# Two conditioned layers of feed-forward, attention and convolution blocks

A Trainium2 kernel in raw Bass, and a series of changes to it. Each change is traced through the code, then its result is given.

The sync queue streams weights into two-slot buffers, the scalar engine rounds each slot to a high part, the vector engine subtracts to get the low part, and the tensor engine forms each product with these weights from three matmuls into PSUM banks. Conditioning columns come in 36 units of two halves: a half is scaled by `c_act` and summed over four steps counted on `ada_step`, then the tensor engine reduces the sum across partitions and counts it on `ada_red`. The first four units run before the first block and use four `start_slots`: the two halves of `ada_raw` and the still unused `xs` and `probs`. In these units the vector engine sums the first half into `ada_sum`, the tensor engine accumulates the second half directly in `acc[n]` and adds the reduced sum, and `keep_mod` adds the bias columns and writes the result into `mod`. Counting semaphores alone order the engines and the DMA queues.

## The inputs

The reference program's inputs, by name, type and shape:

~~~text
x: float32 [1, 256, 1024]
c: float32 [1, 1024]
positions: int32 [1, 256]
norm_gain: float32 [2, 3, 1024]
w_ada: float32 [2, 1024, 9216]
b_ada: float32 [2, 9216]
w_ffn_up: float32 [2, 2, 1024, 5632]
w_ffn_down: float32 [2, 2, 2816, 1024]
attn_w_qkv: float32 [1, 1024, 1536]
attn_b_qkv: float32 [1, 1536]
attn_q_gain: float32 [1, 64]
attn_k_gain: float32 [1, 64]
attn_sinks: float32 [1, 16]
attn_w_o: float32 [1, 1024, 1024]
attn_b_o: float32 [1, 1024]
conv_w_in: float32 [1, 1024, 3072]
conv_w: float32 [1, 3, 1024]
conv_w_out: float32 [1, 1024, 1024]
~~~

## The kernel

This version passes the check below. Parts that the changes do not touch are left out, as marked.

~~~python
from contextlib import ExitStack
import math
import numpy as np
import concourse.bass as bass
from concourse import mybir
from concourse.alu_op_type import AluOpType as ALU
F32 = mybir.dt.float32
F32R = mybir.dt.float32r
I32 = mybir.dt.int32
ACT = mybir.ActivationFunctionType
AX = mybir.AxisListType
P = 128
D = 1024
T = 256
KC = D // P
FF = 2816
NF = FF // P
HEADS, KV, HD = 16, 4, 64
GROUP = HEADS // KV
HALF = HD // 2
EPS = 1e-6
N_ADA = 9
UP = 2 * KC * P
DN = D
AW = 512
AC = AW // P
KH = KC // 2
ADA_UNITS = 2 * N_ADA * D // AW
N_ADA_START = 2 * D // AW
MASKED = -3.0e38
FFN0, ATTN, FFN1, FFN2, CONV, FFN3 = range(6)
UPS = [NF, 6, NF, NF, 12, NF]
DOWNS = [NF, KC, NF, NF, KC, NF]
U0 = [sum(UPS[:n]) for n in range(6)]
D0 = [sum(DOWNS[:n]) for n in range(6)]
N_UP, N_DOWN = sum(UPS), sum(DOWNS)
FFN_NUMBER = {FFN0: 0, FFN1: 1, FFN2: 2, FFN3: 3}
ADA_OF = {FFN0: (N_ADA_START, NF // 2)}
ADA_ATTN = N_ADA_START + NF // 2
# ... lines 40 to 42 left out
COLS = {}
# ... lines 44 to 49 left out
N_COLS = _at
S_COLS = 3 * P
def build(nc, x_t, cols_d, pos_d, bv_d, ident_d, ones_d, heads_d, mask_d, w_ada, w_up, w_down, w_qkv, w_o,
# ... lines 53 to 55 left out
    def first_row(ph):
        return FFN_NUMBER[ph] * NF if ph in FFN_NUMBER else 0
    with ExitStack() as ctx:
        def sb(name, shape, dt=F32):
            return ctx.enter_context(nc.sbuf_tensor(name, shape, dt))
        def sem(name):
            return ctx.enter_context(nc.semaphore(name))
# ... lines 63 to 121 left out
        acc = [ctx.enter_context(nc.psum_tensor(f"acc{n}", [P, 2 * T], F32)) for n in range(4)]
        pair = [ctx.enter_context(nc.psum_tensor(f"pair{n}", [P, 2 * T], F32)) for n in range(2)]
        stat = ctx.enter_context(nc.psum_tensor("stat", [P, 2 * T], F32))
        aux = ctx.enter_context(nc.psum_tensor("aux", [P, 2 * T], F32))
# ... lines 126 to 137 left out
        c_done = sem("c_done")
        ada_step = sem("ada_step")
        ada_red = sem("ada_red")
        ada_fin = sem("ada_fin")
        x_done, sq_done, mean_done, rstd_done = sem("x_done"), sem("sq_done"), sem("mean_done"), sem("rstd_done")
# ... lines 143 to 147 left out
            "biased", "squared", "head_mean", "head_rstd", "rope_step", "rot_done"))
        v_done, scored, masked, soft_step, exp_done, norm_done = (sem(n) for n in (
            "v_done", "scored", "masked", "soft_step", "exp_done", "norm_done"))
        shift_done, pt_ready, pt_done, pv_done, of_done, oh_done, ol_done = (sem(n) for n in (
            "shift_done", "pt_ready", "pt_done", "pv_done", "of_done", "oh_done", "ol_done"))
        cv_c, cv_in, cv_step, cv_pad = sem("cv_c"), sem("cv_in"), sem("cv_step"), sem("cv_pad")
        def col(name, a=0, n=None):
            lo, hi = COLS[name]
            return cols[:, lo + a:hi if n is None else lo + a + n]
        def mod_cols(layer, v):
            at = (layer * N_ADA + v) * KC
            return mod[:, at:at + KC]
        N_CONST_DMAS = 4
        start_slots = [(ada_raw[:, 0, :], ada_in[0]), (ada_raw[:, 1, :], ada_in[1]),
                       (xs[:, :, :].rearrange("p k t -> p (k t)"), start_in[0]),
                       (probs[:, :, :, :].rearrange("p a g n -> p (a g n)")[:, 0:KH * AW], start_in[1])]
        norm_of = {FFN0: (0, 0), ATTN: (0, 1), FFN1: (0, 2), FFN2: (1, 0), CONV: (1, 1), FFN3: (1, 2)}
        block = ctx.enter_context(nc.Block())
        def ada_bank(n):
            return acc[n] if isinstance(n, int) and n < N_ADA_START else aux
        @block.sync
        def _(sp):
            def load_up(ph, f, s):
                n = U0[ph] + f
                if not isinstance(n, int) or n >= 2:
                    sp.wait_ge(up_lo_done, n - 1)
                sp.dma_start(up_raw[:, s, :],
                             up_of[ph][bass.ds(first_row(ph) + f, 1), :, :].rearrange("a p n -> p (a n)")
                             ).then_inc(up_in[s], 16)
            def load_down(ph, f, s):
                n = D0[ph] + f
                if not isinstance(n, int) or n >= 2:
                    sp.wait_ge(dn_lo_done, n - 1)
                sp.dma_start(dn_raw[:, s, :],
                             down_of[ph][bass.ds(first_row(ph) + f, 1), :, :].rearrange("a p n -> p (a n)")
                             ).then_inc(dn_in[s], 16)
            def load_start(h):
                slot, landed = start_slots[h % 4]
                if h >= 4:
                    if h % 2:
                        sp.wait_ge(ada_red, (h - 4) // 2 + 1)
                    else:
                        sp.wait_ge(ada_step, 4 * (h - 4) + 2 * KH)
                sp.dma_start(slot, w_ada[h, :, :]).then_inc(landed, 16)
            sp.dma_start(cols[:, :], cols_d).then_inc(cols_in, 16)
            sp.dma_start(pos[:, :], pos_d.partition_broadcast(P)).then_inc(pos_in, 16)
            for h in range(4):
                load_start(h)
            sp.dma_start(x[:, :, :], x_t.rearrange("(k p) t -> p k t", p=P)).then_inc(x_in, 16)
            sp.dma_start(mean_w[:, :], ones_d).then_inc(mean_w_in, 16)
            for h in range(4, 2 * N_ADA_START):
                load_start(h)
            load_up(FFN0, 0, 0)
            load_up(FFN0, 1, 1)
            load_down(FFN0, 0, 0)
            sp.dma_start(bv[:, :], bv_d.partition_broadcast(P)).then_inc(consts_in, 16)
            sp.dma_start(ident[:, :], ident_d).then_inc(consts_in, 16)
            sp.dma_start(head_w[:, :], heads_d).then_inc(consts_in, 16)
            sp.dma_start(mask[:, :], mask_d).then_inc(consts_in, 16)
            def ffn_loads(ph, ups_there=False):
                if not ups_there:
                    load_up(ph, 0, 0)
                    load_up(ph, 1, 1)
                if ph != FFN0:
                    load_down(ph, 0, 0)
                with sp.Fori(1, NF // 2) as i:
                    load_up(ph, 2 * i, 0)
                    load_down(ph, 2 * i - 1, 1)
                    load_up(ph, 2 * i + 1, 1)
                    load_down(ph, 2 * i, 0)
                load_down(ph, NF - 1, 1)
            ffn_loads(FFN0, ups_there=True)
            for kind, n in (("u", 0), ("d", 0), ("u", 1), ("u", 2), ("d", 1), ("u", 3), ("d", 2), ("u", 4),
                            ("u", 5), ("d", 3), ("next", 0), ("next", 1), ("d", 4), ("d", 5), ("d", 6), ("d", 7)):
                if kind == "next":
                    load_up(FFN1, n, n)
                else:
                    (load_up if kind == "u" else load_down)(ATTN, n, n % 2)
            ffn_loads(FFN1, ups_there=True)
            ffn_loads(FFN2)
            for i in range(4):
# ... lines 229 to 236 left out
            for j in range(KC):
                sp.wait_ge(x_done, 6 * KC + j + 1 - KC)
                sp.dma_start(out_t[j * P:(j + 1) * P, :], x[:, j, :]).then_inc(stored, 16)
            sp.wait_ge(stored, 16 * KC)
        @block.scalar
        def _(act):
            def round_up(n, s):
                if isinstance(n, int) and n >= N_UP:
                    return
                act.wait_ge(up_in[s], 8 * (n - s) + 16)
                if not isinstance(n, int) or n >= 2:
                    act.wait_ge(up_done, n - 1)
                nc.scalar.activation(up_hi[:, s, :], up_raw[:, s, :], ACT.Copy).then_inc(up_hi_done, 1)
            def round_down(n, s):
                if isinstance(n, int) and n >= N_DOWN:
                    return
                act.wait_ge(dn_in[s], 8 * (n - s) + 16)
                if not isinstance(n, int) or n >= 2:
                    act.wait_ge(dn_done, n - 1)
                nc.scalar.activation(dn_hi[:, s, :], dn_raw[:, s, :], ACT.Copy).then_inc(dn_hi_done, 1)
            def load_table(function):
                nc.scalar.activation(table[:, :], col("eps"), function)
            def load_half(n, s):
                if isinstance(n, int) and n >= ADA_UNITS:
                    return
                if isinstance(n, int) and n == N_ADA_START:
                    act.wait_ge(ada_red, 3)
                else:
                    act.wait_ge(ada_step, 8 * n + 4 * s - 4)
                act.dma_start(ada_raw[:, s, :],
                              w_ada[bass.ds(2 * n + s, 1), :, :].rearrange("a p n -> p (a n)")
                              ).then_inc(ada_in[s], 16)
            def squares(ph):
                load_table(ACT.Ln)
                for j in range(KC):
                    if ph == FFN0:
                        if j == 0:
                            act.wait_ge(x_in, 16)
                    else:
                        act.wait_ge(x_done, (ph - 1) * KC + j + 1)
                    nc.scalar.activation(sq[:, j, :], x[:, j, :], ACT.Square).then_inc(sq_done, 1)
            def scale(ph):
                act.wait_ge(mean_done, ph + 1)
                nc.scalar.activation(ln_ms[:, :], stat[:, 0:T], ACT.Ln, bias=col("eps")).then_inc(ln_done, 1)
                act.wait_ge(ln_done, ph + 1)
                nc.scalar.activation(rstd[:, :], ln_ms[:, :], ACT.Exp, scale=-0.5).then_inc(rstd_done, 1)
            def shifted(ph):
                layer, sub = norm_of[ph]
                shift = mod_cols(layer, 3 * sub)
                for j in range(KC):
                    act.wait_ge(xs_done, ph * KC + j + 1)
                    nc.scalar.activation(h_hi[:, j, :], xs[:, j, :], ACT.Identity,
                                         bias=shift[:, j:j + 1]).then_inc(hh_done, 1)
                if ph in FFN_NUMBER:
                    load_table(ACT.Silu)
            def norm(ph):
                squares(ph)
                scale(ph)
                shifted(ph)
            def hidden(ph, f, s):
                g = FFN_NUMBER[ph] * NF + f
                act.wait_ge(up_done, U0[ph] + f + 1)
                nc.scalar.activation(gate_s[:, s, :], pair[s][:, 0:T], ACT.Silu).then_inc(gate_done, 1)
                if not isinstance(f, int) or f >= 2:
                    act.wait_ge(dn_done, D0[ph] + f - 1)
                act.wait_ge(prod_done, g + 1)
                nc.scalar.activation(a_hi[:, s, :], prod[:, s, :], ACT.Copy).then_inc(ah_done, 1)
            def ffn(ph):
                first, count = ADA_OF[ph]
                def period(f, s, n):
                    hidden(ph, f, s)
                    round_up(U0[ph] + f + 2, s)
                    round_down(D0[ph] + f + 1, 1 - s)
                    if n is not None:
                        load_half(n + 1, s)
                last = NF // 2 - 1
                if ph != FFN0:
                    norm(ph)
                if ph == FFN2:
                    round_down(D0[ph], 0)
                    load_half(first, 1)
                stop = min(last, count - 1) if count else last
                period(0, 0, first if count else None)
                period(1, 1, first if count else None)
                with act.Fori(1, stop) as i:
                    period(2 * i, 0, first + i if count else None)
                    period(2 * i + 1, 1, first + i if count else None)
                for i in range(stop, last):
                    period(2 * i, 0, first + i if i < count else None)
                    period(2 * i + 1, 1, first + i if i < count else None)
                period(NF - 2, 0, first + last if count > last else None)
                hidden(ph, NF - 1, 1)
                round_up(U0[ph] + NF + 1, 1)
            act.wait_ge(cols_in, 16)
            nc.scalar.activation(c_act[:, :], col("c"), ACT.Silu).then_inc(c_done, 1)
            act.wait_ge(tab_step, 8)
            for t in range(2):
# ... lines 334 to 345 left out
            def bias_square(n, b):
                act.wait_ge(up_done, U0[ATTN] + (1 if n == 0 else n + 2))
                if n >= 1:
                    act.wait_ge(rope_step, 5 * n)
                for t in range(2):
                    ins = nc.scalar.activation(qk_t[:, t * T:(t + 1) * T], pair[(0 if n == 0 else n + 1) % 2][:, t * T:(t + 1) * T],
                                               ACT.Identity, bias=b[:, t:t + 1]).then_inc(biased, 1)
                act.wait_ge(biased, 2 * n + 2)
                nc.scalar.activation(qk_sq[:, :], qk_t[:, :], ACT.Square).then_inc(squared, 1)
            def head_scale(n):
                act.wait_ge(head_mean, n + 1)
                nc.scalar.activation(qk_r[:, :], stat[:, 0:T], ACT.Ln, bias=col("eps")).then_inc(head_rstd, 1)
                act.wait_ge(head_rstd, 2 * n + 1)
                nc.scalar.activation(qk_r[:, :], qk_r[:, :], ACT.Exp, scale=-0.5).then_inc(head_rstd, 1)
            def exps(r):
                act.wait_ge(soft_step, 5 * r + 5)
                s = r % 2
                for b in range(2):
                    for g in range(KV):
                        e = probs[:, s, g, 0:P] if b == 0 else probs[:, s, g, P:S_COLS]
                        nc.scalar.activation(e, e, ACT.Exp, bias=nm_col[:, s, b * KV + g:b * KV + g + 1],
                                             accum_out=su_col[:, s, b * KV + g:b * KV + g + 1]).then_inc(exp_done, 1)
                nc.scalar.activation(es_col[:, s, :], sd_col[:, s, :], ACT.Exp).then_inc(exp_done, 1)
            def outputs(r):
                for g in range(KV):
                    n = KV * r + g
                    act.wait_ge(pt_ready, n + 1)
                    if n >= 2:
                        act.wait_ge(pv_done, n - 1)
                    nc.scalar.activation(p_t[:, g % 2, :], acc[2 + g % 2][:, 0:S_COLS], ACT.Copy).then_inc(pt_done, 1)
                    if g % 2:
                        t = 2 * r + g // 2
# ... lines 378 to 409 left out
            for i in range(KC // 2):
                for s in range(2):
# ... lines 412 to 414 left out
                    round_up(U0[CONV] + u + 2, u % 2)
                    if s == 0 and i:
                        round_down(D0[CONV] + 2 * i - 1, 1)
                for s in range(2):
                    act.wait_ge(cv_step, 10 * i + 2 * s + 8)
                    if s == 0 and i:
                        act.wait_ge(dn_done, D0[CONV] + 2 * i)
                    nc.scalar.activation(a_hi[:, s, :], cv_y[:, s, :], ACT.Copy).then_inc(ah_done, 1)
# ... lines 423 to 429 left out
        def _(dve):
            def rest_up(n, s):
                if isinstance(n, int) and n >= N_UP:
                    return
                dve.wait_ge(up_hi_done, n + 1)
                nc.vector.tensor_tensor(up_lo[:, s, :], up_raw[:, s, :], up_hi[:, s, :].bitcast(F32),
                                        ALU.subtract).then_inc(up_lo_done, 1)
            def rest_down(n, s):
                if isinstance(n, int) and n >= N_DOWN:
                    return
                dve.wait_ge(dn_hi_done, n + 1)
                nc.vector.tensor_tensor(dn_lo[:, s, :], dn_raw[:, s, :], dn_hi[:, s, :].bitcast(F32),
                                        ALU.subtract).then_inc(dn_lo_done, 1)
            def keep_mod(n):
                dve.wait_ge(ada_red, n + 1)
                nc.vector.tensor_tensor(mod[:, bass.ds(AC * n, AC)], ada_bank(n)[:, 0:AC],
                                        cols[:, bass.ds(COLS["b_ada"][0] + AC * n, AC)],
                                        ALU.add).then_inc(ada_fin, 1)
            def ada_half(n, s, keep=True):
                if s == 0 and keep:
                    keep_mod(n - 1)
                slot = ada_raw[:, s, :]
                if isinstance(n, int) and n < N_ADA_START:
                    slot, landed = start_slots[2 * n % 4]
                    dve.wait_ge(landed, 16 * (n // 2 + 1))
                else:
                    dve.wait_ge(ada_in[s], 16 * (n - 1))
                for k in range(KH):
                    w = slot[:, k * AW:(k + 1) * AW]
                    c = c_act[:, s * KH + k:s * KH + k + 1]
                    if s == 0 and k == 0:
                        nc.vector.tensor_scalar(ada_sum[:, :], w, c, None, ALU.mult).then_inc(ada_step, 1)
                    else:
                        dve.wait_ge(ada_step, 8 * n + 4 * s + k)
                        whole = isinstance(n, int) and n < N_ADA_START and k == KH - 1
                        nc.vector.scalar_tensor_tensor(out=ada_sum[:, :], in0=w, scalar=c, in1=ada_sum[:, :],
                                                       op0=ALU.mult, op1=ALU.add).then_inc(ada_step, 1 + KH * whole)
            small = [0]
            def column(ins):
                ins.then_inc(col_step, 1)
                small[0] += 1
                dve.wait_ge(col_step, small[0])
            def prepare(ph, units):
                layer, sub = norm_of[ph]
                dve.wait_ge(ada_fin, units)
                column(nc.vector.scalar_tensor_tensor(
                    out=a_col[:, :], in0=mod_cols(layer, 3 * sub + 1), scalar=1.0,
                    in1=col("gain", (3 * layer + sub) * KC, KC), op0=ALU.add, op1=ALU.mult))
            def add_output(ph):
                layer, sub = norm_of[ph]
                column(nc.vector.tensor_scalar(g_col[:, :], mod_cols(layer, 3 * sub + 2),
                                               0.5 if ph in FFN_NUMBER else 1.0, None, ALU.mult))
                for j in range(KC):
                    if j % 2 == 0 and j < KC - 2:
                        dve.wait_ge(bank_done, 3 * ph + j // 2 + 1)
                    elif j == KC - 2:
                        dve.wait_ge(dn_done, D0[ph] + DOWNS[ph])
                    nc.vector.scalar_tensor_tensor(out=x[:, j, :], in0=acc[j // 2][:, (j % 2) * T:(j % 2 + 1) * T],
                                                   scalar=g_col[:, j:j + 1], in1=x[:, j, :],
                                                   op0=ALU.mult, op1=ALU.add).then_inc(x_done, 1)
            def norm(ph):
                dve.wait_ge(rstd_done, ph + 1)
                layer, sub = norm_of[ph]
                shift = mod_cols(layer, 3 * sub)
                def rest(j):
                    dve.wait_ge(hh_done, ph * KC + j + 1)
                    nc.vector.scalar_tensor_tensor(out=h_lo[:, j, :], in0=xs[:, j, :], scalar=shift[:, j:j + 1],
                                                   in1=h_hi[:, j, :].bitcast(F32), op0=ALU.add,
                                                   op1=ALU.subtract).then_inc(h_done, 1)
                for j in range(KC):
                    nc.vector.scalar_tensor_tensor(out=xs[:, j, :], in0=x[:, j, :], scalar=a_col[:, j:j + 1],
                                                   in1=rstd[:, :], op0=ALU.mult, op1=ALU.mult).then_inc(xs_done, 1)
                    if j >= 2:
                        rest(j - 2)
                rest(KC - 2)
                rest(KC - 1)
            def hidden(ph, f, s):
                g = FFN_NUMBER[ph] * NF + f
                dve.wait_ge(gate_done, g + 1)
                nc.vector.tensor_tensor(prod[:, s, :], gate_s[:, s, :], pair[s][:, T:2 * T], ALU.mult).then_inc(prod_done, 1)
                dve.wait_ge(ah_done, AH0[ph] + f + 1)
                nc.vector.tensor_tensor(a_lo[:, s, :], prod[:, s, :], a_hi[:, s, :].bitcast(F32),
                                        ALU.subtract).then_inc(al_done, 1)
            def ffn(ph, rest_first):
                first, count = ADA_OF[ph]
                if ph != FFN0:
                    norm(ph)
                if rest_first:
                    rest_down(D0[ph], 0)
                if PENDING_HALF[ph] is not None:
                    ada_half(PENDING_HALF[ph], 1)
                def period(f, s, n, keep=True):
                    hidden(ph, f, s)
                    if n is not None:
                        ada_half(n, s, keep)
                    rest_up(U0[ph] + f + 2, s)
                    rest_down(D0[ph] + f + 1, 1 - s)
                last = NF // 2 - 1
                period(0, 0, first if count else None, KEEP_FIRST[ph])
                period(1, 1, first if count else None)
                with dve.Fori(1, min(last, count) if count else last) as i:
                    period(2 * i, 0, first + i if count else None)
                    period(2 * i + 1, 1, first + i if count else None)
                if count and count < last:
                    period(2 * count, 0, None)
                    keep_mod(first + count - 1)
                    period(2 * count + 1, 1, None)
                    for f in range(2 * count + 2, 2 * last):
                        period(f, f % 2, None)
                period(NF - 2, 0, first + last if count > last else None)
                hidden(ph, NF - 1, 1)
                add_output(ph)
                rest_up(U0[ph] + NF + 1, 1)
            PENDING_HALF = {ph: None for ph in ADA_OF}
            PENDING_HALF[FFN2] = ADA_OF[FFN1][0] + NF // 2 - 1
            KEEP_FIRST = {FFN0: False, FFN1: False, FFN2: True, FFN3: False}
            nc.vector.memset(ones_c[:, :], 1.0).then_inc(cv_pad, 1)
            nc.vector.memset(cv_u[:, :, 0:2], 0.0).then_inc(cv_pad, 1)
            dve.wait_ge(cols_in, 16)
# ... lines 549 to 553 left out
            magic = 1.5 * 2 ** 23
            steps = [0]
            def angle(ins):
                ins.then_inc(tab_step, 1)
                steps[0] += 1
                dve.wait_ge(tab_step, steps[0])
            angle(nc.vector.tensor_scalar(ang[:, 0, :], pos[:, :], col("inv_freq"), None, ALU.mult))
            angle(nc.vector.tensor_scalar(ang[:, 1, :], ang[:, 0, :], 1 / two_pi, magic, ALU.mult, ALU.add))
            angle(nc.vector.tensor_scalar(ang[:, 1, :], ang[:, 1, :], magic, None, ALU.subtract))
            for part in (part1, part2, part3):
                angle(nc.vector.scalar_tensor_tensor(out=ang[:, 0, :], in0=ang[:, 1, :], scalar=-part, in1=ang[:, 0, :],
                                                     op0=ALU.mult, op1=ALU.add))
            pi = float(np.nextafter(np.float32(math.pi), np.float32(0)))
            angle(nc.vector.tensor_scalar(ang[:, 0, :], ang[:, 0, :], pi, -pi, ALU.min, ALU.max))
            angle(nc.vector.scalar_tensor_tensor(out=ang[:, 1, :], in0=ang[:, 0, :], scalar=-1.0, in1=ang[:, 0, :],
                                                 op0=ALU.mult, op1=ALU.max))
            dve.wait_ge(c_done, 1)
            for n in range(N_ADA_START):
                if n:
                    dve.wait_ge(ada_red, n)
                ada_half(n, 0, keep=False)
            for n in range(N_ADA_START):
                keep_mod(n)
            rest_up(0, 0)
            prepare(FFN0, N_ADA_START)
            norm(FFN0)
            rest_up(1, 1)
            rest_down(0, 0)
            ffn(FFN0, False)
            rope = [0]
            def rotate(n, gain, dst):
                def step(ins):
                    ins.then_inc(rope_step, 1)
                    rope[0] += 1
                dve.wait_ge(head_rstd, 2 * n + 2)
                for t in range(2):
                    step(nc.vector.scalar_tensor_tensor(out=qk_n[:, t * T:(t + 1) * T], in0=qk_t[:, t * T:(t + 1) * T],
                                                        scalar=gain[:, t:t + 1], in1=qk_r[:, :],
                                                        op0=ALU.mult, op1=ALU.mult))
                dve.wait_ge(rope_step, rope[0])
                step(nc.vector.tensor_tensor(qk_c[:, :], qk_n[:, :], cos2[:, :], ALU.mult))
                step(nc.vector.tensor_tensor(qk_s[:, :], qk_n[:, :], sin2[:, :], ALU.mult))
                dve.wait_ge(rope_step, rope[0])
                step(nc.vector.tensor_tensor(dst[:, 0:T], qk_c[:, 0:T], qk_s[:, T:2 * T], ALU.subtract))
                nc.vector.tensor_tensor(dst[:, T:2 * T], qk_c[:, T:2 * T], qk_s[:, 0:T], ALU.add).then_inc(rot_done, 1)
            def softmax_columns(r):
                s = r % 2
                for g in range(KV):
                    dve.wait_ge(scored, KV * r + g + 1)
                    nc.vector.scalar_tensor_tensor(out=probs[:, s, g, :], in0=acc[g % 2][:, 0:S_COLS], scalar=HD ** -0.5,
                                                   in1=mask[:, :], op0=ALU.mult, op1=ALU.add).then_inc(masked, 1)
                dve.wait_ge(masked, KV * r + KV)
                nc.vector.tensor_reduce(m_col[:, s, 0:KV], probs[:, s, :, 0:P], AX.X, ALU.max).then_inc(soft_step, 1)
# ... lines 607 to 610 left out
                dve.wait_ge(soft_step, 5 * r + 3)
                nc.vector.tensor_scalar(nm_col[:, s, :], m_col[:, s, :], -1.0, None, ALU.mult).then_inc(soft_step, 1)
                nc.vector.tensor_tensor(sd_col[:, s, :], sink, m_col[:, s, :], ALU.subtract).then_inc(soft_step, 1)
            def normalise(r):
                s = r % 2
                dve.wait_ge(exp_done, 9 * r + 9)
                column(nc.vector.tensor_tensor(de_col[:, s, :], su_col[:, s, :], es_col[:, s, :], ALU.add))
                column(nc.vector.reciprocal(ri_col[:, s, :], de_col[:, s, :]))
                for g in range(KV):
                    for b in range(2):
                        e = probs[:, s, g, 0:P] if b == 0 else probs[:, s, g, P:S_COLS]
                        nc.vector.tensor_scalar(e, e, ri_col[:, s, b * KV + g:b * KV + g + 1], None,
                                                ALU.mult).then_inc(norm_done, 1)
            def rest_outputs(r):
                for t in (2 * r, 2 * r + 1):
                    dve.wait_ge(oh_done, t + 1)
                    nc.vector.tensor_tensor(o_lo[:, t, :], o_f[:, t, :], o_hi[:, t, :].bitcast(F32),
                                            ALU.subtract).then_inc(ol_done, 1)
# ... lines 629 to 635 left out
            for b in range(2):
                nc.vector.tensor_tensor(v_sb[:, b, :], pair[1][:, b * T:(b + 1) * T], bv[:, :], ALU.add).then_inc(v_done, 1)
            rest_up(U0[ATTN] + 3, 1)
            rotate(0, col("k_gain"), k_rot)
# ... lines 640 to 668 left out
            for i in range(KC // 2):
                def conv(s):
# ... lines 671 to 674 left out
                    nc.vector.tensor_tensor(u[:, 2:2 + T], gate_s[:, s, :], pair[(3 * i + s) % 2][:, T:2 * T],
                                            ALU.mult).then_inc(cv_in, 1)
                    dve.wait_ge(cv_in, j + 1)
                    for w in range(3):
                        tap = col("conv_w", w * KC + j, 1)
                        if w == 0:
                            nc.vector.tensor_scalar(prod[:, s, :], u[:, 0:T], tap, None, ALU.mult).then_inc(cv_step, 1)
                        else:
                            dve.wait_ge(cv_step, n0[0])
                            nc.vector.scalar_tensor_tensor(out=prod[:, s, :], in0=u[:, w:w + T], scalar=tap,
                                                           in1=prod[:, s, :], op0=ALU.mult, op1=ALU.add).then_inc(cv_step, 1)
                        n0[0] += 1
                n0 = [10 * i]
# ... lines 688 to 695 left out
                for s in range(2):
                    nc.vector.tensor_tensor(cv_y[:, s, :], prod[:, s, :], pair[(3 * i + 2) % 2][:, s * T:(s + 1) * T],
                                            ALU.mult).then_inc(cv_step, 2)
                    n0[0] += 2
                for s in range(2):
# ... lines 701 to 712 left out
        def _(pe):
            def three(out, w_hi, w_lo, m_hi, m_lo, start, stop):
                nc.tensor.matmul(out, w_hi, m_hi, start=start, stop=False, skip_group_check=True)
                nc.tensor.matmul(out, w_hi, m_lo, start=False, stop=False, skip_group_check=True)
                return nc.tensor.matmul(out, w_lo, m_hi, start=False, stop=stop, skip_group_check=True)
            def up(ph, f, s, first=False):
                pe.wait_ge(up_lo_done, U0[ph] + f + 1)
                for k in range(KC):
                    if first:
                        pe.wait_ge(h_done, ph * KC + k + 1)
                    for c in range(2):
                        at = (2 * k + c) * P
                        ins = three(pair[s][:, c * T:(c + 1) * T], up_hi[:, s, at:at + P], up_lo[:, s, at:at + P],
                                    h_hi[:, k, :], h_lo[:, k, :], k == 0 and c == 0, k == KC - 1)
                ins.then_inc(up_done, 1)
            def down(n, s, m_hi, m_lo, first=False, last=False):
                pe.wait_ge(dn_lo_done, n + 1)
                for j in range(KC):
                    ins = three(acc[j // 2][:, (j % 2) * T:(j % 2 + 1) * T], dn_hi[:, s, j * P:(j + 1) * P],
                                dn_lo[:, s, j * P:(j + 1) * P], m_hi, m_lo, first and j % 2 == 0, last)
                    if last and j % 2 and j < KC - 1:
                        ins.then_inc(bank_done, 1)
                ins.then_inc(dn_done, 1)
            def norm(ph):
                for j in range(KC):
                    pe.wait_ge(sq_done, ph * KC + j + 1)
                    ins = nc.tensor.matmul(stat[:, 0:T], mean_w[:, :], sq[:, j, :], start=j == 0, stop=j == KC - 1)
                ins.then_inc(mean_done, 1)
            def ada_reduce(n):
                pe.wait_ge(ada_step, 8 * n + 8)
                if not isinstance(n, int) or n >= 1:
                    pe.wait_ge(ada_fin, n)
                for c in range(AC):
                    ins = nc.tensor.matmul(aux[:, c:c + 1], ada_sum[:, c * P:(c + 1) * P], ones_c[:, :],
                                           start=True, stop=True)
                ins.then_inc(ada_red, 1)
            def ada_start(n):
                slot, landed = start_slots[(2 * n + 1) % 4]
                pe.wait_ge(landed, 16 * (n // 2 + 1))
                for k in range(KH):
                    for c in range(AC):
                        nc.tensor.matmul(acc[n][:, c:c + 1], slot[:, k * AW + c * P:k * AW + (c + 1) * P],
                                         c_act[:, KH + k:KH + k + 1], start=k == 0 and c == 0, stop=False,
                                         skip_group_check=True)
                pe.wait_ge(ada_step, 8 * n + 8)
                for c in range(AC):
                    ins = nc.tensor.matmul(acc[n][:, c:c + 1], ada_sum[:, c * P:(c + 1) * P], ones_c[:, :],
                                           start=False, stop=True, skip_group_check=True)
                ins.then_inc(ada_red, 1)
            def ffn(ph, reduce_first):
                first, count = ADA_OF[ph]
                def up_f(f, s):
                    if not isinstance(f, int) or f >= 2:
                        pe.wait_ge(prod_done, FFN_NUMBER[ph] * NF + f - 1)
                    up(ph, f, s, isinstance(f, int) and f == 0)
                def down_f(f, s, **kw):
                    pe.wait_ge(al_done, AH0[ph] + f + 1)
                    down(D0[ph] + f, s, a_hi[:, s, :], a_lo[:, s, :], **kw)
                if ph != FFN0:
                    norm(ph)
                up_f(0, 0)
                if reduce_first:
                    ada_reduce(first - 1)
                up_f(1, 1)
                down_f(0, 0, first=True)
                last = NF // 2 - 1
                def body(i, reduce):
                    up_f(2 * i, 0)
                    if reduce:
                        ada_reduce(first + i - 1)
                    down_f(2 * i - 1, 1)
                    up_f(2 * i + 1, 1)
                    down_f(2 * i, 0)
                stop = min(last, count) if count else last
                with pe.Fori(1, stop) as i:
                    body(i, count > 0)
                for i in range(stop, last):
                    body(i, i == count)
                up_f(NF - 2, 0)
                if count > last:
                    ada_reduce(first + last - 1)
                down_f(NF - 3, 1)
                up_f(NF - 1, 1)
                down_f(NF - 2, 0)
                down_f(NF - 1, 1, last=True)
# ... lines 798 to 806 left out
            def head_norm(n):
                pe.wait_ge(squared, n + 1)
                if n:
                    pe.wait_ge(head_rstd, 2 * n - 1)
                for t in range(2):
                    ins = nc.tensor.matmul(stat[:, 0:T], head_w[:, :], qk_sq[:, t * T:(t + 1) * T],
                                           start=t == 0, stop=t == 1)
                ins.then_inc(head_mean, 1)
            def scores(r):
                pe.wait_ge(rot_done, r + 2)
                q = q_rot[:, r % 2, :]
                for g in range(KV):
# ... lines 819 to 821 left out
                    for b in range(2):
                        out = acc[g % 2][:, b * P:S_COLS if b else P]
                        for t in range(2):
                            ins = nc.tensor.matmul(out, q[rows, t * T + b * P:t * T + (b + 1) * P],
                                                   k_rot[rows, t * T:t * T + (b + 1) * P],
                                                   start=t == 0, stop=t == 1)
                    ins.then_inc(scored, 1)
            def turn(r, g):
                n = KV * r + g
                pe.wait_ge(norm_done, 2 * n + 2)
                if n >= 2:
                    pe.wait_ge(pt_done, n - 1)
                for c in range(3):
                    ins = nc.tensor.transpose(acc[2 + g % 2][:, c * P:(c + 1) * P],
                                              probs[:, r % 2, g, c * P:(c + 1) * P], ident[:, :])
                ins.then_inc(pt_ready, 1)
            def weigh(r, g):
                n = KV * r + g
# ... lines 840 to 846 left out
                for b, c, start, stop in ((0, 0, True, True), (0, 1, True, False), (1, 2, False, True)):
                    q = 0 if c == 0 else P
                    ins = nc.tensor.matmul(aux[rows, q:q + P], v_sb[:, b, g * HD:(g + 1) * HD],
                                           p_t[:, g % 2, c * P:(c + 1) * P], start=start, stop=stop)
                ins.then_inc(pv_done, 1)
            def heads(r):
                turn(r, 0)
                for g in range(KV):
                    if g + 1 < KV:
                        turn(r, g + 1)
                    weigh(r, g)
# ... lines 858 to 860 left out
            for b in range(2):
                for k in range(KC):
# ... lines 863 to 869 left out
                    ins = nc.tensor.matmul(out, h_hi[:, k, blk], up_lo[:, 1, at:at + T], start=False, stop=k == KC - 1,
                                           skip_group_check=True)
            ins.then_inc(up_done, 1)
            ada_reduce(ADA_ATTN - 1)
            head_norm(0)
# ... lines 875 to 900 left out
            def down_pair(i):
                for s in range(2):
                    t = 2 * i + s
                    pe.wait_ge(al_done, AH0[CONV] + t + 1)
                    down(D0[CONV] + t, s, a_hi[:, s, :], a_lo[:, s, :], first=t == 0, last=t == KC - 1)
# ... lines 906 to 920 left out
def kernel(x, c, positions, norm_gain, w_ada, b_ada, w_ffn_up, w_ffn_down, attn_w_qkv, attn_b_qkv,
# ... lines 922 to 925 left out
    def chunks(v):
        return np.asarray(v).reshape(-1, KC, P).transpose(2, 0, 1).reshape(P, -1)
# ... lines 928 to 930 left out
    def per_half(g):
        return np.broadcast_to(np.asarray(g)[0].reshape(1, 2, HALF).transpose(0, 2, 1), (KV, HALF, 2)).reshape(P, 2)
# ... lines 933 to 935 left out
    parts = {
# ... lines 937 to 939 left out
        "inv_freq": np.tile(inv, KV)[:, None], "half_pi": np.full((P, 1), math.pi / 2, f32),
# ... lines 941 to 974 left out
    aps = [nc.dram_tensor(n, a.shape, mybir.dt.from_np(a.dtype), kind="ExternalInput").ap() for n, a in arrays.items()]
    aps.append(nc.dram_tensor("out_t", (D, T), F32, kind="ExternalOutput").ap())
# ... lines 977 to 980 left out
~~~

## The check

Each version is built for the chip and then run in the instruction-level simulator with its race detector on. The run must end, and the outputs must be finite and agree with the reference within bounds. A version can fail by a data race (a PSUM bank conflict among them), a semaphore race, a deadlock, NaN or inf, wrong values, a read of memory that it has not written, or a refusal by the build. The simulator fills memory that was never written with NaN and refuses most reads of bytes that still belong to an earlier tile.

## Change 1, to the kernel above

~~~diff
--- before.py
+++ after.py
@@ -163,6 +163,8 @@
                        (probs[:, :, :, :].rearrange("p a g n -> p (a g n)")[:, 0:KH * AW], start_in[1])]
         norm_of = {FFN0: (0, 0), ATTN: (0, 1), FFN1: (0, 2), FFN2: (1, 0), CONV: (1, 1), FFN3: (1, 2)}
         block = ctx.enter_context(nc.Block())
+        def ada_total(n):
+            return qk_n[:, :] if isinstance(n, int) and n < N_ADA_START and n % 2 else ada_sum[:, :]
         def ada_bank(n):
             return acc[n] if isinstance(n, int) and n < N_ADA_START else aux
         @block.sync
@@ -184,10 +186,7 @@
             def load_start(h):
                 slot, landed = start_slots[h % 4]
                 if h >= 4:
-                    if h % 2:
-                        sp.wait_ge(ada_red, (h - 4) // 2 + 1)
-                    else:
-                        sp.wait_ge(ada_step, 4 * (h - 4) + 2 * KH)
+                    sp.wait_ge(ada_step, KH * (h - 3))
                 sp.dma_start(slot, w_ada[h, :, :]).then_inc(landed, 16)
             sp.dma_start(cols[:, :], cols_d).then_inc(cols_in, 16)
             sp.dma_start(pos[:, :], pos_d.partition_broadcast(P)).then_inc(pos_in, 16)
@@ -195,7 +194,7 @@
                 load_start(h)
             sp.dma_start(x[:, :, :], x_t.rearrange("(k p) t -> p k t", p=P)).then_inc(x_in, 16)
             sp.dma_start(mean_w[:, :], ones_d).then_inc(mean_w_in, 16)
-            for h in range(4, 2 * N_ADA_START):
+            for h in (4, 5, 7, 6):
                 load_start(h)
             load_up(FFN0, 0, 0)
             load_up(FFN0, 1, 1)
@@ -448,22 +447,23 @@
             def ada_half(n, s, keep=True):
                 if s == 0 and keep:
                     keep_mod(n - 1)
-                slot = ada_raw[:, s, :]
                 if isinstance(n, int) and n < N_ADA_START:
-                    slot, landed = start_slots[2 * n % 4]
+                    slot, landed = start_slots[(2 * n + s) % 4]
                     dve.wait_ge(landed, 16 * (n // 2 + 1))
                 else:
+                    slot = ada_raw[:, s, :]
                     dve.wait_ge(ada_in[s], 16 * (n - 1))
+                total = ada_total(n)
                 for k in range(KH):
                     w = slot[:, k * AW:(k + 1) * AW]
                     c = c_act[:, s * KH + k:s * KH + k + 1]
                     if s == 0 and k == 0:
-                        nc.vector.tensor_scalar(ada_sum[:, :], w, c, None, ALU.mult).then_inc(ada_step, 1)
+                        nc.vector.tensor_scalar(total, w, c, None, ALU.mult).then_inc(ada_step, 1)
                     else:
                         dve.wait_ge(ada_step, 8 * n + 4 * s + k)
-                        whole = isinstance(n, int) and n < N_ADA_START and k == KH - 1
-                        nc.vector.scalar_tensor_tensor(out=ada_sum[:, :], in0=w, scalar=c, in1=ada_sum[:, :],
-                                                       op0=ALU.mult, op1=ALU.add).then_inc(ada_step, 1 + KH * whole)
+                        ends = isinstance(n, int) and n == N_ADA_START - 1 and k == KH - 1
+                        nc.vector.scalar_tensor_tensor(out=total, in0=w, scalar=c, in1=total,
+                                                       op0=ALU.mult, op1=ALU.add).then_inc(ada_step, 1 + KH * ends)
             small = [0]
             def column(ins):
                 ins.then_inc(col_step, 1)
@@ -569,12 +569,14 @@
                                                  op0=ALU.mult, op1=ALU.max))
             dve.wait_ge(c_done, 1)
             for n in range(N_ADA_START):
-                if n:
-                    dve.wait_ge(ada_red, n)
+                if n >= 2:
+                    dve.wait_ge(ada_red, n - 1)
                 ada_half(n, 0, keep=False)
+                if n < N_ADA_START - 1:
+                    ada_half(n, 1)
+            rest_up(0, 0)
             for n in range(N_ADA_START):
                 keep_mod(n)
-            rest_up(0, 0)
             prepare(FFN0, N_ADA_START)
             norm(FFN0)
             rest_up(1, 1)
@@ -747,17 +749,19 @@
                                            start=True, stop=True)
                 ins.then_inc(ada_red, 1)
             def ada_start(n):
-                slot, landed = start_slots[(2 * n + 1) % 4]
-                pe.wait_ge(landed, 16 * (n // 2 + 1))
-                for k in range(KH):
-                    for c in range(AC):
-                        nc.tensor.matmul(acc[n][:, c:c + 1], slot[:, k * AW + c * P:k * AW + (c + 1) * P],
-                                         c_act[:, KH + k:KH + k + 1], start=k == 0 and c == 0, stop=False,
-                                         skip_group_check=True)
+                last = n == N_ADA_START - 1
+                if last:
+                    slot, landed = start_slots[(2 * n + 1) % 4]
+                    pe.wait_ge(landed, 16 * (n // 2 + 1))
+                    for k in range(KH):
+                        for c in range(AC):
+                            nc.tensor.matmul(acc[n][:, c:c + 1], slot[:, k * AW + c * P:k * AW + (c + 1) * P],
+                                             c_act[:, KH + k:KH + k + 1], start=k == 0 and c == 0, stop=False,
+                                             skip_group_check=True)
                 pe.wait_ge(ada_step, 8 * n + 8)
                 for c in range(AC):
-                    ins = nc.tensor.matmul(acc[n][:, c:c + 1], ada_sum[:, c * P:(c + 1) * P], ones_c[:, :],
-                                           start=False, stop=True, skip_group_check=True)
+                    ins = nc.tensor.matmul(acc[n][:, c:c + 1], ada_total(n)[:, c * P:(c + 1) * P], ones_c[:, :],
+                                           start=not last and c == 0, stop=True, skip_group_check=True)
                 ins.then_inc(ada_red, 1)
             def ffn(ph, reduce_first):
                 first, count = ADA_OF[ph]
~~~

The change lets the vector engine sum both halves of the first three start units, alternating `ada_sum` with `qk_n`, leaves the tensor engine only the last half, and reorders the slot refills. Two things are to be checked: whether `ada_sum` and `qk_n` are rewritten only after `ada_start` has read them, and whether each `start_slots` buffer is refilled only after its last reader has finished.

Units 0 and 2 sum into `ada_sum`, units 1 and 3 into `qk_n`. `ada_start(n)` reads the sum behind `pe.wait_ge(ada_step, 8 * n + 8)` and adds to `ada_red` on its last matmul; the Trainium skill's page "PSUM — Partial Sum Buffer" has matmuls complete in program order. The vector engine rewrites `ada_sum` in unit 2 behind `dve.wait_ge(ada_red, n - 1)` at 1, and `qk_n` in unit 3 behind it at 2. Unit 4 and `rotate` follow `keep_mod(3)`, which waits for 4. Every rewrite follows the read.

Slots 0 to 3 are first read in steps 1–4, 5–8, 9–12 and 13–16, all on the vector engine. `sp.wait_ge(ada_step, KH * (h - 3))` asks for 4, 8, 16 and 12 in the order 4, 5, 7, 6. Of the start loads those sixteen steps need only 0 to 3, and they need no `ada_red`, so each wait is met, behind its slot's last reader. `load_half` refills `ada_raw` at `ada_red` 3, and `ada_start(2)` has waited for step 24, the end of unit 2's reads of both halves.

Verdict: it passes the check.

Result: the version passed the check.

## Change 2, on top of change 1

~~~diff
--- before.py
+++ after.py
@@ -259,7 +259,7 @@
                 if isinstance(n, int) and n >= ADA_UNITS:
                     return
                 if isinstance(n, int) and n == N_ADA_START:
-                    act.wait_ge(ada_red, 3)
+                    act.wait_ge(ada_step, KH * (5 + s))
                 else:
                     act.wait_ge(ada_step, 8 * n + 4 * s - 4)
                 act.dma_start(ada_raw[:, s, :],
@@ -461,9 +461,8 @@
                         nc.vector.tensor_scalar(total, w, c, None, ALU.mult).then_inc(ada_step, 1)
                     else:
                         dve.wait_ge(ada_step, 8 * n + 4 * s + k)
-                        ends = isinstance(n, int) and n == N_ADA_START - 1 and k == KH - 1
                         nc.vector.scalar_tensor_tensor(out=total, in0=w, scalar=c, in1=total,
-                                                       op0=ALU.mult, op1=ALU.add).then_inc(ada_step, 1 + KH * ends)
+                                                       op0=ALU.mult, op1=ALU.add).then_inc(ada_step, 1)
             small = [0]
             def column(ins):
                 ins.then_inc(col_step, 1)
~~~

The change makes `load_half` wait on `ada_step` instead of `ada_red` for unit `N_ADA_START`, and makes every accumulation step in `ada_half` add one to `ada_step`. Two things are to be checked: whether the vector engine has finished with `ada_raw[:, s, :]` once `ada_step` reaches `KH * (5 + s)`, and whether `ada_step` reaches `8 * n + 8` for every unit that `ada_start` awaits.

Slots 0 and 1 of `start_slots` are the two halves of `ada_raw`, and their last readers before unit 4 are `ada_half(2, 0)` and `ada_half(2, 1)`. Units 0 and 1 take 16 steps, so these readers are steps 17 to 20 and 21 to 24. `KH * (5 + s)` is 20 and 24: each half has been fully read, and this place holds.

Every step now adds one. The start loop runs seven halves, because `if n < N_ADA_START - 1:` gives unit 3 no second one, so `ada_step` stands at 28. `ada_start` for units 0 to 2 asks for 8, 16 and 24 and brings `ada_red` to 3. `ada_start(3)` multiplies the last half itself, which adds nothing to `ada_step`, and stops at `pe.wait_ge(ada_step, 8 * n + 8)`, 32.

The vector engine stops in `keep_mod(3)` at `dve.wait_ge(ada_red, n + 1)`, 4. That increment lies behind the tensor engine's wait, and the next `ada_step` increment lies in `ffn(FFN0)`, behind `keep_mod(3)`. The circle is closed and neither engine moves.

Verdict: it deadlocks.

Result: the version deadlocked.

~~~text
DeadlockException: Deadlock detected!
simulate(): machine quiescent with 35 timeline(s) still parked — deadlock:
  core 0 I-1495: parked on SemWait { wait: SyncWait { sync_type: semaphore, id: 123, ant_name: Some("ada_red"), wait_mode: sem_ge_imm, wait_value: Some(4), wait_reg: None }, receive_overhead_ns: 7 }
  core 0 I-1497: parked on DeviceAcquire { device: Engine { engine: DVE, component: WAIT_STAGE }, role: OTHER, parts: DeviceParts { mask: 65535, mode: 0 } }
  core 0 I-1499: parked on DeviceAcquire { device: Engine { engine: DVE, component: WAIT_STAGE }, role: OTHER, parts: DeviceParts { mask: 65535, mode: 0 } }
  core 0 I-2724: parked on DeviceAcquire { device: Engine { engine: PE, component: WAIT_STAGE }, role: OTHER, parts: DeviceParts { mask: 65535, mode: 0 } }
[cut]
~~~

## Change 3, on top of change 1

~~~diff
--- before.py
+++ after.py
@@ -186,7 +186,10 @@
             def load_start(h):
                 slot, landed = start_slots[h % 4]
                 if h >= 4:
-                    sp.wait_ge(ada_step, KH * (h - 3))
+                    if h % 2:
+                        sp.wait_ge(ada_red, (h - 4) // 2 + 1)
+                    else:
+                        sp.wait_ge(ada_step, 4 * (h - 4) + 2 * KH)
                 sp.dma_start(slot, w_ada[h, :, :]).then_inc(landed, 16)
             sp.dma_start(cols[:, :], cols_d).then_inc(cols_in, 16)
             sp.dma_start(pos[:, :], pos_d.partition_broadcast(P)).then_inc(pos_in, 16)
@@ -259,7 +262,7 @@
                 if isinstance(n, int) and n >= ADA_UNITS:
                     return
                 if isinstance(n, int) and n == N_ADA_START:
-                    act.wait_ge(ada_red, 3)
+                    act.wait_ge(ada_step, KH * (5 + s))
                 else:
                     act.wait_ge(ada_step, 8 * n + 4 * s - 4)
                 act.dma_start(ada_raw[:, s, :],
~~~

The change makes `load_start` wait on `ada_red` for odd halves and a recomputed `ada_step` count for even ones, and moves the first `load_half` waits from `ada_red` to `ada_step`. Two things are to be checked: whether each `load_start` wait follows the slot's last read and can be met in the order 4, 5, 7, 6, and whether `KH * (5 + s)` follows the last read of `ada_raw[:, s, :]`.

Slots 0 to 3 are first read by the vector engine in steps 1–4, 5–8, 9–12 and 13–16. For h = 4 the wait is `ada_step` at 8, past step 4. For h = 5 it is `ada_red` at 1, and `ada_start(0)` has waited for `ada_step` at 8. For h = 7 it is `ada_red` at 2, and `ada_start(1)` has waited for 16. For h = 6 it is `ada_step` at 16, past step 12. Each wait follows its slot's last read. Units 0 and 1 use loads 0 to 3 only and skip `dve.wait_ge(ada_red, n - 1)`, so `ada_step` reaches 16 and `ada_red` reaches 2 without any refill. The order 4, 5, 7, 6 can be met.

The halves of `ada_raw` hold loads 4 and 5, which `ada_half(2, 0)` and `ada_half(2, 1)` read in steps 17–20 and 21–24. The tensor engine reads only slot 7 % 4 = 3, which is `probs`. `KH * (5 + s)` is 20 and 24, the count after the last read of each half.

Verdict: it passes the check.

Result: the version passed the check.

## Change 4, on top of change 1

~~~diff
--- before.py
+++ after.py
@@ -194,7 +194,7 @@
                 load_start(h)
             sp.dma_start(x[:, :, :], x_t.rearrange("(k p) t -> p k t", p=P)).then_inc(x_in, 16)
             sp.dma_start(mean_w[:, :], ones_d).then_inc(mean_w_in, 16)
-            for h in (4, 5, 7, 6):
+            for h in range(4, 2 * N_ADA_START):
                 load_start(h)
             load_up(FFN0, 0, 0)
             load_up(FFN0, 1, 1)
@@ -259,7 +259,7 @@
                 if isinstance(n, int) and n >= ADA_UNITS:
                     return
                 if isinstance(n, int) and n == N_ADA_START:
-                    act.wait_ge(ada_red, 3)
+                    act.wait_ge(ada_step, KH * (5 + s))
                 else:
                     act.wait_ge(ada_step, 8 * n + 4 * s - 4)
                 act.dma_start(ada_raw[:, s, :],
~~~

The change issues the last four start loads in ascending order and makes `load_half` wait on `ada_step` instead of `ada_red` for unit `N_ADA_START`. Two things are to be checked: whether every `load_start` wait can be met, after the slot's last read, in the ascending order, and whether `ada_step` at `KH * (5 + s)` means that `ada_raw[:, s, :]` has been fully read.

`load_start` waits for `KH * (h - 3)`, which is 4, 8, 12 and 16 for h = 4, 5, 6 and 7, so in ascending order each wait asks for four steps more than the one before. Slot h % 4 was last read by the vector engine in steps 1–4, 5–8, 9–12 and 13–16, the four halves of units 0 and 1. Those units read loads 0 to 3, issued ahead of all four waits, and `if n >= 2:` spares them any wait on `ada_red`. Steps 1 to 16 therefore run without a refill, and each wait is met just after its slot's last read. Unit 3's two slots land on `start_in[0]` and `start_in[1]`, one load each, so swapping 6 and 7 leaves both counts at 32.

Loads 4 and 5 fill `ada_raw[:, 0, :]` and `ada_raw[:, 1, :]`. `ada_half(2, 0)` reads the first in steps 17–20 and `ada_half(2, 1)` the second in steps 21–24. `KH * (5 + s)` is 20 for s = 0 and 24 for s = 1, so each half has been fully read when `load_half` overwrites it.

Verdict: it passes the check.

Result: the version passed the check.

## Change 5, on top of change 1

~~~diff
--- before.py
+++ after.py
@@ -259,7 +259,7 @@
                 if isinstance(n, int) and n >= ADA_UNITS:
                     return
                 if isinstance(n, int) and n == N_ADA_START:
-                    act.wait_ge(ada_red, 3)
+                    act.wait_ge(ada_step, KH * (5 + s))
                 else:
                     act.wait_ge(ada_step, 8 * n + 4 * s - 4)
                 act.dma_start(ada_raw[:, s, :],
~~~

The change replaces the `ada_red` wait in `load_half` for unit `N_ADA_START` with a wait on `ada_step` that differs for each half. Two things are to be checked: whether `ada_step` at `KH * (5 + s)` implies that the last reader of `ada_raw[:, s, :]` has finished, and whether the earlier loads counted on `ada_in[s]` have landed before the new one is issued.

Of the start units, 0 and 2 use slots 0 and 1, the two halves of `ada_raw`. The vector engine reads them in `ada_half`; the tensor engine reads only the slot of load 7, which is `probs`. Each step of units 0 to 2 adds one to `ada_step`, so unit 2 reads half 0 in steps 17–20 and half 1 in steps 21–24. `KH * (5 + s)` is 20 and 24, the count after each half's last reader. The wait can be met wherever the old one could: `ada_red` at 3 needs `ada_start(2)`, which itself waits for `ada_step` at 24.

`ada_in[s]` counts load s and load s + 4 before the new one, 32 in all. `ada_half(2, s)` starts with `dve.wait_ge(landed, 16 * (n // 2 + 1))`, which is 32, ahead of the steps that bring `ada_step` to 20 or 24. Both earlier loads have landed when `act.dma_start` is issued. The new load raises the count to 48, the value of `16 * (n - 1)` that `ada_half(4, s)` awaits.

Verdict: it passes the check.

Result: the version passed the check.

## Change 6, on top of change 5

~~~diff
--- before.py
+++ after.py
@@ -569,14 +569,12 @@
                                                  op0=ALU.mult, op1=ALU.max))
             dve.wait_ge(c_done, 1)
             for n in range(N_ADA_START):
-                if n >= 2:
-                    dve.wait_ge(ada_red, n - 1)
+                if n:
+                    dve.wait_ge(ada_red, n)
                 ada_half(n, 0, keep=False)
-                if n < N_ADA_START - 1:
-                    ada_half(n, 1)
-            rest_up(0, 0)
             for n in range(N_ADA_START):
                 keep_mod(n)
+            rest_up(0, 0)
             prepare(FFN0, N_ADA_START)
             norm(FFN0)
             rest_up(1, 1)
~~~

The change makes the vector engine's start loop call `ada_half` only for the first half of each unit, wait for `ada_red` at `n`, and run `rest_up(0, 0)` after the `keep_mod` calls. Two things are to be checked: whether `ada_step` reaches the `8 * n + 8` that `ada_start` awaits in every unit, and whether the second half of every unit enters the sum left in `acc[n]`.

`ada_half(0, 0, keep=False)` makes four steps, and `KH * ends` is zero because `ends` needs n == `N_ADA_START - 1`. `ada_step` stands at 4 after unit 0. `ada_start(0)` waits for `8 * n + 8`, which is 8. The vector engine enters n = 1 and meets `dve.wait_ge(ada_red, n)`, which asks for 1 while `ada_red` is 0. The first increment of `ada_red` is on the last matmul of `ada_start(0)`, behind the wait for 8. The fifth increment of `ada_step` is in `ada_half(1, 0)`, behind the wait for `ada_red`. Neither engine moves. `load_start(5)` also asks for 8, so the sync queue stops as well.

In `ada_start`, the matmuls on the slot itself run only under `if last:`, so for units 0 to 2 only `ada_total(n)` enters `acc[n]`. With no call of `ada_half(n, 1)`, that total holds the first half alone. This is a second fault and would give wrong `mod` columns, but the first is met before it: the vector engine stops ahead of unit 1, and no `keep_mod` is reached.

Verdict: it deadlocks.

Result: the version deadlocked.

~~~text
DeadlockException: Deadlock detected!
simulate(): machine quiescent with 37 timeline(s) still parked — deadlock:
  Core 0: DVE waits for PE, PE waits for DVE.
  The program has branches, so an instruction said to be still to come may never run.
  Core 0: DVE is stuck at I-1434 (EventSemaphore, just before kernel.py:461): ada_red (Sem123) is 0 and must be >= 1. PE I-2652 (Matmult, kernel.py:761) would add 1, but comes 3 instructions after I-2649, where PE is stuck; 12 more instructions would add to it.
  Core 0: PE is stuck at I-2649 (Matmult, kernel.py:761): a
~~~
